# A change to a kernel

A Trainium2 kernel in Tile. Each change is traced through the code before it is run; then its result is given, and at the end why.

## The inputs

From the reference program:

~~~python
D_MODEL = 1024
BATCH = 1
SEQ = 2048
DEPTH = 2
GRID_W = 64
CTX_LEN = 256
N_MIXERS = 2
N_RWKV = (DEPTH + N_MIXERS - 1) // N_MIXERS
N_MLA = DEPTH // N_MIXERS
NORM_EPS = 1e-6
RWKV_HEAD = 64
RWKV_HEADS = D_MODEL // RWKV_HEAD
DECAY_LORA = 64
ICLR_LORA = 64
GN_EPS = 64e-5
N_DIR = 2
MLA_HEADS = 16
QK_NOPE = 64
QK_ROPE = 32
V_HEAD = 64
Q_LORA = 384
KV_LORA = 256
MLA_GATE = MLA_HEADS * V_HEAD
MLA_IN = Q_LORA + KV_LORA + QK_ROPE + MLA_GATE
ROPE_THETA = 10000.0
Q_BLOCK = 128
kernel_name = 'hybrid_rwkv7_mla_dit_prefix'
_drawn_inputs = setup_inputs
def setup_inputs(seed: int = 0) -> dict:
    key = jax.random.key(seed)
    ks = iter(jax.random.split(key, 40))
    nrm = lambda shape, scale: scale * jax.random.normal(next(ks), shape, jnp.float32)
    D, NR, NM = D_MODEL, N_RWKV, N_MLA
    return {
        'x': nrm((BATCH, SEQ, D), 1.0),
        'c': nrm((BATCH, D), 1.0),
        'ctx': nrm((BATCH, CTX_LEN, D), 1.0),
        'c_ctx': nrm((D,), 1.0),
        'norm_g': 1.0 + nrm((DEPTH, D), 0.05),
        'mod_w': nrm((DEPTH, D, 3 * D), 0.5 * D ** -0.5),
        'mod_b': nrm((DEPTH, 3 * D), 0.05),
        'rwkv_mu': jax.random.uniform(next(ks), (NR, 6, D), jnp.float32),
        'rwkv_w_in': nrm((NR, 4, D, D), D ** -0.5),
        'rwkv_w0': jax.random.uniform(next(ks), (NR, N_DIR, D), jnp.float32, -6.0, -1.0),
        'rwkv_w1': nrm((NR, N_DIR, D, DECAY_LORA), D ** -0.5),
        'rwkv_w2': nrm((NR, N_DIR, DECAY_LORA, D), 0.5 * DECAY_LORA ** -0.5),
        'rwkv_a0': nrm((NR, N_DIR, D), 0.1),
        'rwkv_a1': nrm((NR, N_DIR, D, ICLR_LORA), D ** -0.5),
        'rwkv_a2': nrm((NR, N_DIR, ICLR_LORA, D), 0.5 * ICLR_LORA ** -0.5),
        'rwkv_k_k': 0.85 + nrm((NR, D), 0.05),
        'rwkv_k_a': 1.0 + nrm((NR, D), 0.05),
        'rwkv_r_k': nrm((NR, RWKV_HEADS, RWKV_HEAD), 0.1),
        'rwkv_lnx_g': 1.0 + nrm((NR, D), 0.05),
        'rwkv_lnx_b': nrm((NR, D), 0.02),
        'rwkv_w_out': nrm((NR, D, D), D ** -0.5),
        'mla_w_in': nrm((NM, D, MLA_IN), D ** -0.5),
        'mla_q_norm_g': 1.0 + nrm((NM, Q_LORA), 0.05),
        'mla_w_qb': nrm((NM, Q_LORA, MLA_HEADS * (QK_NOPE + QK_ROPE)), Q_LORA ** -0.5),
        'mla_kv_norm_g': 1.0 + nrm((NM, KV_LORA), 0.05),
        'mla_w_kvb': nrm((NM, KV_LORA, MLA_HEADS * (QK_NOPE + V_HEAD)), KV_LORA ** -0.5),
        'mla_w_out': nrm((NM, MLA_GATE, D), MLA_GATE ** -0.5),
        'final_g': 1.0 + nrm((D,), 0.05),
    }
def setup_inputs(seed=0):
    import zlib
    import numpy as np
    out = dict(_drawn_inputs(seed))
    spreads = {}
    factors = {'ctx': 3.32,
     'c_ctx': 4.531,
     'norm_g': 3.912,
     'rwkv_w1': 8.0,
     'rwkv_w2': 8.0,
     'rwkv_a0': 8.0,
     'rwkv_k_k': 3.102,
     'rwkv_k_a': 3.37,
     'rwkv_lnx_g': 8.0,
     'rwkv_lnx_b': 8.0,
     'mla_q_norm_g': 8.0,
     'mla_w_qb': 4.229,
     'mla_kv_norm_g': 8.0}
    for name, (base, spread) in spreads.items():
        noise = np.random.default_rng([zlib.crc32(name.encode()), seed]).standard_normal(out[name].shape)
        drawn = base * np.exp(spread * noise) if base else spread * noise
        out[name] = __import__('jax').numpy.asarray(drawn.astype(out[name].dtype))
    for name, factor in factors.items():
        out[name] = (out[name] * factor).astype(out[name].dtype)
    return out
~~~

## The kernel

This version passes the check below. Parts that the changes do not touch are left out, as marked.

~~~python
import itertools
import math
from contextlib import ExitStack
import numpy as np
import concourse.bass as bass
import concourse.bacc as _bacc
import concourse.tile as _tile
from concourse import mybir
from concourse.bass_utils import run_bass_kernel_spmd
F32 = mybir.dt.float32
F32R = mybir.dt.float32r
AF = mybir.ActivationFunctionType
ALU = mybir.AluOpType
PSUM = bass.MemoryType.PSUM
DRAM = bass.MemoryType.DRAM
P = 128
D = 1024
KT = 8
NCTX = 256
SEQ = 2048
T = NCTX + SEQ
NH = 16
HD = 64
C = 32
# ... lines 25 to 29 left out
BLOCKS = [(0, NCTX)] + [(NCTX + 512 * i, 512) for i in range(4)]
# ... lines 31 to 50 left out
def _consts():
# ... lines 52 to 73 left out
    parts = {"ident": ident, "ind": ind.reshape(128, 256), "indt": indt.reshape(128, 1024), "indc": indc.reshape(128, 256), "smask": smask,
# ... lines 75 to 93 left out
def revlast(ap):
    step, n = ap.ap[-1]
# ... lines 96 to 100 left out
class Build:
# ... lines 102 to 105 left out
    def run(self, upto=99):
        nc, tc = self.nc, self.tc
        with ExitStack() as es:
            self.dp = es.enter_context(tc.tile_pool(name="dram", bufs=1, space=DRAM))
            self.cp = es.enter_context(tc.tile_pool(name="persist", bufs=1))
# ... lines 111 to 140 left out
    def params(self):
        nc, ins, cp = self.nc, self.ins, self.cp
# ... lines 143 to 160 left out
        with self.tc.tile_pool(name="pp_sb", bufs=2) as sp, self.tc.tile_pool(name="pp_ps", bufs=2, space=PSUM) as pp:
# ... lines 162 to 192 left out
    def mod_gen(self, groups, ahead, sp, pp, wtile, ptag, rtag):
        nc, ins, cp = self.nc, self.ins, self.cp
# ... lines 195 to 199 left out
        units = [(l, c0, w, n, kt, c) for l, c0, w, n in groups for kt in range(KT) for c in range(0, 4 * w, n)]
        ring = [chunk(*u) for u in units[:ahead]]
        yield
        for j, (l, c0, w, n, kt, c) in enumerate(units):
# ... lines 204 to 207 left out
                ps = pp.tile([P, 512], F32, name="ps_g", tag=ptag)
# ... lines 209 to 220 left out
                pt = pp.tile([P, 4, P], F32, name="ps_g", tag=ptag)
# ... lines 222 to 233 left out
        for l, mc in mcs.items():
# ... lines 235 to 237 left out
            B = cp.tile([P, KT, 2], F32, name=f"modB{l}")
# ... lines 239 to 248 left out
            pg = pp.tile([P, 512], F32, name="ps_g", tag=ptag)[0:16, 0:P]
# ... lines 250 to 279 left out
        ps = pp.tile([P, KT, 8], F32, name="ps_e", tag="ps_l")
# ... lines 281 to 355 left out
        for t0, _ in BLOCKS:
# ... lines 357 to 376 left out
        for eng, k0, k1 in ((nc.vector, 0, dv), (nc.gpsimd, dv, KT)):
# ... lines 378 to 427 left out
    def project_block(self, t0, W, bp, wp, tp, pp, ind, indt, smask, w2d, sol):
        nc, ins, col = self.nc, self.ins, self.col
        nch = W // C
        c0 = t0 // C
# ... lines 432 to 481 left out
        pss = pp.tile([P, 512], F32, name="ps_s", bufs=1)
# ... lines 483 to 526 left out
        pb = pp.tile([P, 512], F32, name="ps_s", bufs=1)
# ... lines 528 to 616 left out
        for _ in sh[0]:
# ... lines 618 to 621 left out
        for _ in range(depth):
# ... lines 623 to 661 left out
                ps = pp.tile([P, 512], F32, name="ps_g")[:, :GB]
# ... lines 663 to 677 left out
        for _ in mod:
            yield BREAK
    def presplit_wout(self):
# ... lines 681 to 683 left out
        with self.tc.tile_pool(name="sc_w", bufs=1, side="right") as fb:
# ... lines 685 to 764 left out
            pt = pp.tile([P, 2, FB], F32, name="ps_g")
# ... lines 766 to 778 left out
    def ro_out(self, fb, pp, st, ws):
# ... lines 780 to 792 left out
        for f in range(KT):
# ... lines 794 to 803 left out
            ps = pp.tile([P, 2, FB], F32, name="ps_g")
            for i in range(2):
                nc.tensor.matmul(ps[:, 1, i * P:(i + 1) * P], xi[:, i, c * P:(c + 1) * P], self.ident, is_transpose=True)
            for k, (hi, lo) in enumerate(w):
# ... lines 808 to 812 left out
            nc.scalar.copy(z, wide(ps[:, 1, :]))
# ... lines 814 to 824 left out
    def ro_norm(self, fb, pp, st):
        nc = self.nc
        na, nb = st["h"]
        sst = pp.tile([P, 2, FB], F32, name="ps_g")
# ... lines 829 to 832 left out
        pr = pp.tile([P, 2, FB], F32, name="ps_g")
        nc.tensor.matmul(pr[0:2, 0, 0:P], r, self.ident, start=True, stop=True)
        rb = fb.tile([2, P], F32, name="r_rb")
        nc.scalar.copy(rb, pr[0:2, 0, 0:P])
# ... lines 837 to 839 left out
    def readout_filler(self, fb, pp, order, mod):
# ... lines 841 to 845 left out
        next(mod)
        while len(self.ro_done) < 2 * len(todo):
            for _ in range(MU):
                next(mod, None)
            for g in list(post):
                if next(g, BREAK) == BREAK:
# ... lines 852 to 854 left out
            if out:
                st, g, _ = out[0]
                next(g)
                out[0][2] += 1
                last = out[0][2] == KT
                if last:
                    out.pop(0)
                    post.append(itertools.chain(g, self.ro_norm(fb, pp, st)))
                    done_o += 1
            for _ in range(2 if last else 1 if done_f else FF):
                if not feat:
                    break
                if feat[0][1] is None:
# ... lines 868 to 871 left out
                    next(feat[0][1])
# ... lines 873 to 876 left out
                next(feat[0][1])
                feat[0][2] += 1
                if feat[0][2] == KT:
                    for _ in mod:
                        pass
                    st = feat.pop(0)[0]
                    out.append([st, self.ro_out(fb, pp, st, ws), 0])
                    next(out[-1][1])
                    done_f += 1
            for _ in range(FS if done_f == 0 and started < 2 else 1):
                if not stats:
                    if started == len(todo) or self.now <= todo[started]["at"]:
                        break
                    stats.append([todo[started], self.ro_stats(fb, todo[started]), 0])
# ... lines 891 to 894 left out
                next(g)
                stats[0][2] += 1
                if c == 7:
                    feat.append([st, None, 0])
# ... lines 899 to 903 left out
    def solve_pool(self, es):
        self.svp = es.enter_context(self.tc.tile_pool(name="solve", bufs=1))
        self.Nd = [self.scr(f"Nd{i}", [32, P, 32]) for i in range(2)]
        self.TT = {}
    def solve(self, n):
# ... lines 909 to 918 left out
        for s in range(31):
            for eng, N, j0, j1 in ((nc.vector, Na, 0, min(s + 1, JS)), (nc.gpsimd, Nb, JS, s + 1)):
# ... lines 921 to 924 left out
                tmp = sp.tile([P, 160 if j0 == 0 else 176], F32, name="tmpa" if j0 == 0 else "tmpb")
                tv = tmp[:, :k * w].rearrange("p (j t) -> p j t", t=w)
# ... lines 927 to 943 left out
    def scan(self, upto):
# ... lines 945 to 947 left out
        with ExitStack() as top:
            top.enter_context(tc.manual_schedule(engines={mybir.EngineType.PE}))
            pg = top.enter_context(tc.tile_pool(name="fl_ps", bufs=2, space=PSUM))
            es = top.enter_context(ExitStack())
            bp = es.enter_context(tc.tile_pool(name="sc_big", bufs=1))
            sp = es.enter_context(tc.tile_pool(name="sc_sb", bufs=2))
            pp = es.enter_context(tc.tile_pool(name="sc_ps", bufs=2, space=PSUM))
# ... lines 955 to 976 left out
            def load_half(d, m):
                if m >= NCH // 2:
                    return
                B = BIG[d][m % 2]
                c0 = min(nat(d, 2 * m), nat(d, 2 * m + 1)) * 64
                for e in range(2):
                    r = slice(e * 64, (e + 1) * 64)
                    nc.sync.dma_start(B[r, e::2, 0, :], self.AR[d][:, r, c0:c0 + 128].rearrange("k p t -> p k t"))
            def load_kb(d, m):
                if m >= NCH // 2:
                    return
                c0 = min(nat(d, 2 * m), nat(d, 2 * m + 1)) * 64
                kb = sp.tile([P, 8, 128], F32, name="kbt", bufs=4)
                nc.sync.dma_start(kb, self.KB[d][:, :, c0:c0 + 128].rearrange("k p t -> p k t"))
# ... lines 991 to 997 left out
            def aa(d, i):
                if i >= NCH:
                    return
                B, k0 = big(d, i)
                ck = slice(k0, k0 + 64)
                kb = KBh[(d, i // 2)]
                with tc.high_priority(HP_AA):
                    ps = [pp.tile([P, 4, 64], F32, name="ps_aa", bufs=3) for _ in range(2)]
                    for p in range(8):
                        for e in range(2):
                            o, r = slice(64 * ((e + p + 1) % 2), 64 * ((e + p + 1) % 2) + 64), slice(64 * e, 64 * e + 64)
                            nc.tensor.matmul(ps[e][o, p // 2, :], kb[r, p, ck], B[r, 2 * p + e, 0, ck], start=True, stop=True)
                    for e in range(2):
                        r = slice(64, 128) if e == 0 else slice(0, 64)
                        for p0 in range(2):
                            o = slice(64 * ((e + p0 + 1) % 2), 64 * ((e + p0 + 1) % 2) + 64)
                            nc.vector.tensor_tensor(B[r, 2 * p0 + e::4, 0, ck], ps[e][o], amask[o, d:d + 1, :].to_broadcast([64, 4, 64]), ALU.mult)
            def tr(d, m, half):
# ... lines 1016 to 1018 left out
                with tc.high_priority(HP_AA):
# ... lines 1020 to 1022 left out
                    for c in range(2):
                        for e in range(2):
                            r = slice(64, 128) if e == 0 else slice(0, 64)
                            nc.scalar.copy(B[r, half * 8 + e:half * 8 + 8:2, 1, c * 64:(c + 1) * 64],
                                           pt[c * 64:(c + 1) * 64, :, e * 64:(e + 1) * 64])
            solve, TT = self.solve, self.TT
            X = {}
            def x_of(d, i):
                (B, k), S = big(d, i), SVU[d][i % 2]
                xp = pp.tile([P, 4, 64], F32, name="ps_xu", bufs=2)
                for h in range(NH):
                    r = slice(32 * (h % 4), 32 * (h % 4) + 32)
                    nc.tensor.matmul(xp[r, h // 4, :], B[:, h, 0, k:k + 32], S[:, h % 2, h // 2, :], start=True, stop=True)
                X[d] = sp.tile([P, 4, 64], F32, name="xs")
                nc.scalar.copy(X[d], xp)
            def u_of(d, i):
                S, tt, c = SVU[d][i % 2], TT[i // CPS], nat(d, i)
                up = pp.tile([P, 4, 64], F32, name="ps_xu", bufs=2)
                for h in range(NH):
                    cls, q = h % 4, h // 4
                    r = slice(32 * cls, 32 * cls + 32)
                    nc.tensor.matmul(up[r, q, :], tt[r, d, q, c % 4, :], X[d][r, q, :], start=True, stop=True)
                for cls in range(4):
                    e = cls % 2
                    ur = slice(96, 128) if e == 0 else slice(32, 64)
# ... lines 1048 to 1050 left out
                    else:
                        nc.scalar.copy(dst, up[32 * cls:32 * cls + 32, :, :])
            def s_of(d, i):
# ... lines 1054 to 1057 left out
                ps = pp.tile([P, 8, 64], F32, name="ps_s", bufs=1)
# ... lines 1059 to 1061 left out
                for e in range(2):
                    r = slice(e * 64, (e + 1) * 64)
                    nc.vector.tensor_tensor(nx[r, e, :, :], ps[r, :, :], self.EC[d][r, :, c:c + 1].to_broadcast([64, 8, 64]), ALU.mult)
            def y_of(d, i):
# ... lines 1066 to 1071 left out
                nc.scalar.copy(ys, yp)
                ylate.append(lambda: nc.scalar.dma_start(self.yd[c // 4][c % 4, d].rearrange("k t x -> (k t) x"), ys.rearrange("p q d -> p (q d)")))
# ... lines 1074 to 1083 left out
            def hp(fn, d, i):
# ... lines 1085 to 1087 left out
            def run_all(g):
                for _ in g:
                    pass
            def filler():
                with tc.tile_pool(name="sc_f", bufs=1, side="right") as fb:
                    yield from self.gate_filler(fb, pg, self.presplit_wout())
                with tc.tile_pool(name="sc_r", bufs=1, side="right") as fb:
# ... lines 1095 to 1104 left out
                    mod = self.mod_gen([(0, 2 * D, 256, D), (1, 0, 384, 1536), (1, 1536, 384, 1536)], 1, fb, pg,
                                       lambda: fb.tile([P, 2 * D], F32, name="modw", tag="f_w", bufs=2), "ps_g", {"tag": "f_w", "bufs": 2})
                    yield from self.readout_filler(fb, pg, order, mod)
            self.credit = 0.0
            fill = filler()
            def fillin(rate):
                self.credit = min(self.credit + rate, rate)
                while self.credit > 0:
                    c = next(fill, BREAK)
# ... lines 1114 to 1125 left out
            next(fill)
# ... lines 1127 to 1133 left out
            sol = iter(())
            for i in range(NCH + 1):
# ... lines 1136 to 1141 left out
                hp(x_of, 0, i)
                hp(s_of, 1, i - 1)
                tr(1, i // 2 + 1, i % 2)
                hp(u_of, 0, i)
                flush_y()
                hp(y_of, 1, i - 1)
                if i % 2:
                    load_kb(1, i // 2 + 2)
                next(sol, None)
                fillin(rate)
                aa(0, i + 1)
                hp(s_of, 0, i)
                next(sol, None)
                refill(1, i - 1)
                hp(x_of, 1, i)
                tr(0, i // 2 + 1, i % 2)
                fillin(rate)
                hp(u_of, 1, i)
                flush_y()
                hp(y_of, 0, i)
                next(sol, None)
                aa(1, i + 1)
                if cc == 1 and 1 < n + 1 < NSB:
                    self.load_tt(n + 1)
                if cc == 0:
                    run_all(sol)
                    sol = solve(n + 2) if n + 2 < NSB else iter(())
                next(sol, None)
            flush_y()
            self.now = 99
# ... lines 1172 to 1178 stand in the diff
    def gate_rows(self, pool, l, i, name):
        nc = self.nc
        g = pool.tile([P, D], F32, name=name, bufs=1)
        nc.sync.dma_start(g, self.gates[l][i:i + 1, :].to_broadcast([P, D]))
        nc.vector.tensor_scalar(g, g, 0.5, None, ALU.mult)
        return g
    def split(self, hi, lo, src, eng=None):
        nc = self.nc
        nc.scalar.copy(hi, src)
        (eng or nc.vector).tensor_tensor(lo, src, hi.bitcast(F32), ALU.subtract)
    MLA_BLOCKS = (BLOCKS[2], BLOCKS[3], BLOCKS[0], BLOCKS[1], BLOCKS[4])
    MLA_UNITS = ((0,), (4, 5), (3, 6), (2, 7), (1, 8))
    @staticmethod
    def units(ap, us):
        z = ap.rearrange("p (m t) -> p m t", t=256)
        return z[:, us[0]:us[-1] + 1:max(1, us[-1] - us[0]), :]
    def mla_in(self, bp, wp, tp, pp, ready):
# ... lines 1196 to 1205 left out
        self.split(kph, kpl, raw[:, :, 0:64], nc.gpsimd)
        plan = []
        for us in self.MLA_UNITS:
# ... lines 1209 to 1211 left out
            plan.append(lat + [("p", 0)] + ([("g", m) for m in range(KT)] if us[0] else []))
# ... lines 1213 to 1223 left out
        def load_h(us, lh, ll):
# ... lines 1225 to 1228 left out
            nc.sync.dma_start(half(rb[:, :W]), self.units(self.rbd.rearrange("(o n) t -> o (n t)", o=1), us).to_broadcast([P, len(us), 256]))
            for k in range(KT):
                hf = tp.tile([P, 512], F32, name="mt", bufs=8)
                for i, u in enumerate(us):
# ... lines 1233 to 1237 left out
                self.split(h[:, :W], l[:, :W], hf[:, :W])
                lh.append(h)
                ll.append(l)
                yield
        def norm(kind, acc, xc, us, W):
# ... lines 1243 to 1251 left out
            def store():
                for i, u in enumerate(us):
                    nc.sync.dma_start(self.latd[:, o:o + nk, 256 * u:256 * u + 256], xc[:, :nk, 256 * i:256 * i + 256])
            late.append(store)
        ws = itertools.chain([next(ws)], ws)
        nxt = [], []
        for k, _ in enumerate(load_h(self.MLA_UNITS[0], *nxt)):
            if k in (7,):
                yield BREAK
        for j, (us, pl) in enumerate(zip(self.MLA_UNITS, plan)):
# ... lines 1262 to 1265 left out
            for i, (kind, m) in enumerate(pl):
                if i + 1 == len(pl) and j + 1 < len(plan):
                    nxt = [], []
                    for _ in load_h(self.MLA_UNITS[j + 1], *nxt):
                        pass
                M = 64 if kind == "p" else P
                hi, lo = (kph, kpl) if kind == "p" else next(ws)
# ... lines 1273 to 1278 left out
                if kind in lats:
# ... lines 1280 to 1290 left out
                    if m == nk - 1:
                        late.append(lambda a=(kind, acc, xc, us, W): norm(*a))
                elif kind == "p":
                    kp = [tp.tile([P, 512], F32, name="mt", bufs=8) for _ in range(2)]
                    if not us[0]:
                        for u in range(2):
                            nc.scalar.copy(kp[u][0:16, :W], ps[32 * u:32 * u + 16, :W])
                    else:
                        self.rope_pair([half(z[0:16, :W]) for z in kp], [half(ps[0:16, :W]), half(ps[32:48, :W])],
                                       [[self.units(self.rope[i][32 * u:32 * u + 16, :], xu) for i in range(2)] for u in range(2)],
                                       [half(tp.tile([P, 512], F32, name="mt", bufs=8)[0:16, :W]) for _ in range(2)])
                    def store(kp=kp, us=us, W=W):
                        for u in range(2):
                            nc.sync.dma_start(self.units(self.kpe[16 * u:16 * u + 16, :], us), half(kp[u][0:16, :W]))
                    late.append(store)
                else:
# ... lines 1307 to 1309 left out
                    def store(th=th, m=m, xu=xu, W=W):
                        nc.sync.dma_start(self.units(self.mG[m], xu), half(th[:, :W]))
                    late.append(store)
# ... lines 1313 to 1315 left out
    def rope_pair(self, out, x, cs, tmp):
        nc = self.nc
        (c0, s0), (c1, s1) = cs
        nc.vector.tensor_tensor(out[0], x[0], c0, ALU.mult)
        nc.vector.tensor_tensor(tmp[0], x[1], s1, ALU.mult)
        nc.vector.tensor_tensor(out[1], x[0], s0, ALU.mult)
        nc.vector.tensor_tensor(tmp[1], x[1], c1, ALU.mult)
        nc.gpsimd.tensor_tensor(out[0], out[0], tmp[0], ALU.subtract)
        nc.gpsimd.tensor_tensor(out[1], out[1], tmp[1], ALU.add)
    def mla_weights(self, bp):
# ... lines 1326 to 1333 left out
        for k in range(3):
            for c, parts in ((slice(0, D), ((0, 64),)), (slice(D, 12 * P), ((64, 16), (80, 16)))):
                raw = bp.tile([P, D], F32, name="wraw", bufs=2)
                o = 0
                for m0, n in parts:
                    nc.sync.dma_start(raw[:, o:o + NH * n].rearrange("p (h m) -> p h m", m=n), wq[k][:, :, m0:m0 + n])
                    o += NH * n
                self.split(wqh[:, k, c], wql[:, k, c], raw[:, :o], nc.gpsimd)
                yield
        for k in range(2):
            for u in range(2):
                rv = bp.tile([P, D], F32, name="wraw", bufs=2)
# ... lines 1346 to 1352 stand in the diff
        def flush():
            todo, late[:] = list(late), []
            for fn in todo:
                fn()
        def tmp():
            return tp.tile([P, 512], F32, name="mt", bufs=8)
        def two(src, W, eng=None):
            h, l = (hp.tile([P, 512], F32R, name="mr", bufs=10)[:, :W] for _ in range(2))
            self.split(h, l, src[:, :W], eng)
            return h, l
        def load(t0, W, res):
            for m in (3, 4, 0, 1, 2) if t0 else (3, 4):
                xc = tmp()
# ... lines 1366 to 1369 left out
                self.split(h[:, :W], l[:, :W], xc[:, :W], nc.vector if m % 2 else nc.gpsimd)
                res[m] = (h, l)
                yield
        def mm3(ps, w, x, W):
            for k, (h, l) in enumerate(x):
# ... lines 1375 to 1377 left out
                nc.tensor.matmul(ps, lo, h[:, :W], start=False, stop=k == len(x) - 1)
        nxt = {}
        for _ in load(*self.MLA_BLOCKS[0], nxt):
            pass
        for j, (t0, W) in enumerate(self.MLA_BLOCKS):
            cur, nxt = nxt, {}
            vx, qx = [cur[3], cur[4]], [cur[m] for m in range(3) if m in cur]
            pre = iter(())
# ... lines 1386 to 1392 stand in the diff
                if not t0:
                    next(pre, None)
                pair = two(ps, W)
                for i, z in enumerate(pair):
                    nc.scalar.dma_start(self.kn[i, p, :, t0:t0 + W].bitcast(F32), z.bitcast(F32))
            for i in range(W // P):
                for n in range(2):
                    ps = pp.tile([P, 512], F32, name="ps_a")
                    for k in range(2):
                        a, b = (z[:, i * P:(i + 1) * P] for z in vx[k])
                        x, y = wkh[:, k, 1, n * 512:(n + 1) * 512], wkl[:, k, 1, n * 512:(n + 1) * 512]
                        nc.tensor.matmul(ps, a, x, start=k == 0, stop=False)
                        nc.tensor.matmul(ps, a, y, start=False, stop=False)
                        nc.tensor.matmul(ps, b, x, start=False, stop=k == 1)
                    flush()
                    vt = tmp()
                    (nc.vector.tensor_copy if n else nc.scalar.copy)(vt, ps)
# ... lines 1410 to 1421 stand in the diff
                        for i, z in enumerate(pair):
                            nc.sync.dma_start(self.qn[i, u, :, xs].bitcast(F32), z.bitcast(F32))
                    late.append(store)
                elif u % 2 == 0:
                    p1 = ps
                else:
                    g = (u - 8) // 2
                    qo = [tmp(), tmp()]
                    self.rope_pair([z[:, :W] for z in qo], [p1[:, :W], ps[:, :W]], [[r[:, xs] for r in self.rope]] * 2,
                                   [tmp()[:, :W] for _ in range(2)])
                    pairs = [two(z, W, nc.gpsimd) for z in qo]
                    def store(g=g, xs=xs, pairs=pairs):
                        for i in range(2):
                            for s in range(2):
                                nc.sync.dma_start(self.qr[8 * g:8 * g + 8, s, 16 * i:16 * i + 16, xs].bitcast(F32), pairs[i][s].bitcast(F32))
# ... lines 1437 to 1444 stand in the diff
        self.kn = self.scrr("kn", [2, KT, P, T])
        self.kpe = self.scr("kpe", [32, T])
        self.V = self.scr("V", [T, D])
        self.mG = self.scr("mG", [KT, P, SEQ])
        self.latd = self.scr("latd", [P, 5, T])
        fill = itertools.chain(fill, [None])
        busy = [True]
        def step():
            c = next(fill)
            if c is None:
                busy[0] = False
            return c
        def ready(us):
            need = {n for u in us for n in (2 * u, 2 * u + 1)}
            while not need <= self.ro_done:
                step()
        with ExitStack() as es:
            cp = es.enter_context(tc.tile_pool(name="ml_c", bufs=1))
            pp = es.enter_context(tc.tile_pool(name="ml_ps", bufs=4, space=PSUM))
            self.m_ones = cp.tile([P, P], F32, name="m_ones")
            nc.vector.memset(self.m_ones, 1.0)
            self.rope = [cp.tile([P, SEQ], F32, name=f"m_rope{i}") for i in range(2)]
            for i in range(2):
                nc.sync.dma_start(self.rope[i], ins["rope"][i])
            wes = es.enter_context(ExitStack())
            prep = None
            bp = es.enter_context(tc.tile_pool(name="ml_big", bufs=1))
            tp = es.enter_context(tc.tile_pool(name="ml_t", bufs=2))
            def weights():
                return self.mla_weights(wes.enter_context(tc.tile_pool(name="ml_wq", bufs=1, side="right")))
            with tc.tile_pool(name="ml_w", bufs=1) as wp:
                credit = 0.0
                for c in self.mla_in(bp, wp, tp, pp, ready):
                    if busy[0]:
                        credit = min(credit + 1.6 * c, 10.0)
                        while credit > 0 and busy[0]:
                            r = step()
                            credit = 0.0 if r in (BREAK, None) else credit - r
                    elif prep is None:
                        prep = weights()
                    else:
                        next(prep, None)
            while busy[0]:
                step()
# ... lines 1489 to 1495 stand in the diff
        NK = T // P
        QG = 512
        NP, NG = NH // 2, SEQ // QG
        WC = 3
        with ExitStack() as es:
            cp = es.enter_context(tc.tile_pool(name="at_c", bufs=1))
            bp = es.enter_context(tc.tile_pool(name="at_k", bufs=2))
            es2 = es.enter_context(ExitStack())
            rp = es2.enter_context(tc.tile_pool(name="at_r", bufs=1))
# ... lines 1505 to 1511 stand in the diff
            idr = rp.tile([P, P], F32R, name="a_idr")
            nc.vector.tensor_copy(idr, self.ident)
            zms = [rp.tile([P, 4, P], F32R, name=f"zm{i}") for i in range(2)]
            for z in zms:
                nc.gpsimd.memset(z.bitcast(F32), 0.0)
# ... lines 1517 to 1528 stand in the diff
                gs = slice(g * QG, (g + 1) * QG)
                qnh, qnl, qr1, qr2 = (qp.tile([P, QG], F32R, name=n, bufs=2 if n == "qnl" else 3) for n in ("qnh", "qnl", "qr1", "qr2"))
                for i, z in enumerate((qnh, qnl)):
                    nc.sync.dma_start(z.bitcast(F32), self.qn[i, p, :, gs].bitcast(F32))
                nc.sync.dma_start(qr1.bitcast(F32), self.qr[2 * p:2 * p + 2, :, :, gs].rearrange("h s r t -> (h s r) t").bitcast(F32))
# ... lines 1534 to 1561 stand in the diff
                for h2 in range(2):
                    o = 32 + 64 * h2
                    (nc.vector.tensor_copy if h2 else nc.scalar.copy)(qr2[o:o + 1, :], pz[o:o + 1, :])
            def scores(kt, q, k):
                ks = slice(kt * P, (kt + 1) * P)
                ps = pp.tile([P, 2, QG], F32, name="ps_s", bufs=2)
                units = ((k[1], q[0], 64), (k[0], q[1], 64), (kr1, q[2], 64), (k[0], q[0], 64), (kr2, q[3], 33))
                for i, (x, y, n) in enumerate(units):
                    for h2 in range(2):
                        r = slice(64 * h2, 64 * h2 + n)
                        nc.tensor.matmul(ps[:, h2, :], x[r, ks], y[r, :], start=i == 0, stop=i == 4)
                pt = tp.tile([P, 2, QG], F32, name="pt", bufs=9)
                nc.scalar.activation(pt, ps, AF.Exp, scale=SCALE)
                return pt
            def add(st, eng, j, *pts):
                for pt in pts:
                    a = st["acc"].get(j)
                    if a is None:
                        a = st["acc"][j] = tp.tile([P, 2, QG], F32, name=f"acc{j}", bufs=2 - j)
                        st["first"][j] = pt
                    elif j in st["first"]:
                        eng.tensor_tensor(a, st["first"].pop(j), pt, ALU.add)
                    else:
                        eng.tensor_tensor(a, a, pt, ALU.add)
            def av(st, n):
                for _ in range(n):
                    kt, pt = st["pend"].pop(0)
                    for h2 in range(2):
                        hs = slice(h2 * 64, (h2 + 1) * 64)
                        nc.tensor.matmul(st["po"][hs, :], st["v"][:, kt, hs], pt[:, h2, :], start=kt == 0, stop=kt == NK - 1)
            def scaled(st):
                ot = st["ot"] = tp.tile([P, QG], F32, name="ot")
                nc.vector.tensor_tensor(ot, st["po"], st["gt"], ALU.mult)
            def sums(st):
                p, g = st["pg"]
                a = st["acc"][0]
                psm = pp.tile([P, 512], F32, name="ps_p", bufs=3)
                for h2 in range(2):
                    nc.tensor.matmul(psm[h2 * 64:(h2 + 1) * 64, :], ones, a[:, h2, :], start=True, stop=True)
                ri = tp.tile([P, QG], F32, name="ri", bufs=1)
# ... lines 1602 to 1604 left out
                (nc.sync if (p, g) != (NP - 1, NG - 1) else nc.gpsimd).dma_start(self.oT[p, :, g * QG:(g + 1) * QG], ot)
            W = {}
            def wout_split(ks):
                w = ins["mla_w_out"][0]
                dst = {}
                if 0 in ks:
                    h, l = (bp.tile([P, T], F32R, name=n) for n in ("knh", "knl"))
                    u = bp.tile([P, NK, P], F32R, name="av").rearrange("p k d -> p (k d)")
                    for i in range(2):
                        dst[i] = h[:, i * D:(i + 1) * D], l[:, i * D:(i + 1) * D]
                    dst[2] = u[:, 0:D], u[:, D:2 * D]
                for k in ks:
                    hi, lo = W[k] = dst.get(k) or (wl[:, k - WC, 0, :], wl[:, k - WC, 1, :])
# ... lines 1618 to 1640 stand in the diff
            wg = iter(())
            for i, (p, g) in enumerate(work):
                q, k, v = nq, kv, kv[2]
                gt = tp.tile([P, QG], F32, name="gt")
                nc.sync.dma_start(gt, self.mG[p, :, g * QG:(g + 1) * QG])
                st = {"pg": (p, g), "v": v, "gt": gt, "pend": [], "first": {}, "acc": {}}
                bg = iter(())
                if i + 1 < len(work):
                    if g + 1 == NG:
                        kv = nkv
                    nq = fq
                    bg = prepass(nq, kv)
                for kt in range(NK):
                    pt = scores(kt, q, k)
                    st["pend"].append((kt, pt))
                    if kt not in (10, 11, 12):
                        add(st, nc.gpsimd, 0, pt)
                    next(bg, None)
                    if kt == 1:
                        if prev:
                            av(prev, 6)
                            scaled(prev)
                            next(bg, None)
                        if i + 2 < len(work):
                            fq = load_q(*work[i + 2])
                    if kt == 2 and g == 0:
                        if p + 1 < NP:
                            nkv = load_pair(p + 1)
                            if p + 2 == NP:
                                wg = wout_split(range(WC, KT))
                        else:
                            for _ in wg:
                                pass
                            wg = wout_split(range(WC))
                    if kt >= 3:
                        next(wg, None)
                    if kt == 7:
                        if prev:
                            sums(prev)
                        st["po"] = pp.tile([P, QG], F32, name="ps_o")
                        av(st, 6)
                        next(bg, None)
                    if kt == 13:
                        add(st, nc.vector, 1, *(x[1] for x in st["pend"] if x[0] in (10, 11, 12)))
                        av(st, 6)
                        next(bg, None)
                nc.gpsimd.tensor_tensor(st["acc"][0], st["acc"][0], st["acc"][1], ALU.add)
                for _ in bg:
                    pass
# ... lines 1690 to 1693 left out
            for _ in wg:
                pass
            es2.close()
            if upto < 7:
                return
            tp = es.enter_context(tc.tile_pool(name="fi_t", bufs=2, reuse_waits="tile"))
            pp = es.enter_context(tc.tile_pool(name="fi_ps", bufs=2, space=PSUM))
            self.finish(tp, pp, W)
    def finish(self, tp, pp, W):
# ... lines 1703 to 1707 left out
        def load(q0):
            x1 = tp.tile([P, 2, KT, P], F32, name="fx1")
            o = []
            for f in range(KT):
# ... lines 1712 to 1715 left out
                self.split(oh, ol, a, nc.gpsimd)
                o.append((oh, ol))
# ... lines 1718 to 1721 left out
        for q0 in range(0, SEQ, NB):
# ... lines 1723 to 1727 left out
            for i in range(2):
                ts = slice(i * P, (i + 1) * P)
                for n in range(2):
                    sl = slice(n * 512, (n + 1) * 512)
# ... lines 1732 to 1747 left out
                for n in range(2):
                    sl = slice(n * 512, (n + 1) * 512)
                    nc.vector.scalar_tensor_tensor(xt[:, i, sl], xt[:, i, sl], r, fg[:, sl], ALU.mult, ALU.mult)
                    nc.sync.dma_start(self.out[0, q0 + i * P:q0 + (i + 1) * P, sl], xt[:, i, sl])
def kernel(**inputs):
    nc = _bacc.Bacc("TRN2", target_bir_lowering=False, num_devices=1)
    ins = {n: nc.dram_tensor(n, s, F32, kind="ExternalInput").ap() for n, s in _SHAPES.items()}
    extra = {"consts": _CONST, "rope": _ROPE}
    for n, a in extra.items():
        ins[n] = nc.dram_tensor(n, a.shape, F32, kind="ExternalInput").ap()
# ... lines 1758 to 1766 left out
~~~

## The check

Each version is built for the chip and then run in the instruction-level simulator with its race detector on. The run must end, and the outputs must be finite and agree with the reference within bounds. A version can fail by a data race, a semaphore race, a deadlock, NaN or inf, wrong values, a read of memory that it has not written, or a refusal by the build. The simulator fills memory that was never written with NaN and refuses most reads of bytes that still belong to an earlier tile. Tile gives a tile its slot at its first write; tiles of one tag take their slots in the order in which the code first writes them, while other ready work may be reordered; a deadlock over slots is found when the kernel is built.

## Change 1, to the kernel above

~~~diff
--- before.py
+++ after.py
@@ -1172,7 +1172,7 @@
             es.close()
             self.sv.close()
             if upto >= 5:
-                self.mla_project(fill)
+                self.mla_project(fill, pg)
             else:
                 run_all(fill)
     fill_rate = (3.8, 7.5)
@@ -1346,7 +1346,7 @@
                 nc.sync.dma_start(rv.rearrange("p (h m) -> p h m", m=64), wk[k, u])
                 self.split(wkh[:, k, u, :], wkl[:, k, u, :], rv, nc.gpsimd)
                 yield
-    def mla_heads(self, bp, tp, pp, hp):
+    def mla_heads(self, bp, tp, pp, hp, pg):
         nc = self.nc
         wqh, wql, wkh, wkl = self.mw
         late = []
@@ -1386,7 +1386,10 @@
             if j + 1 < len(self.MLA_BLOCKS):
                 pre = load(*self.MLA_BLOCKS[j + 1], nxt)
             xs = slice(t0 - NCTX, t0 - NCTX + W)
+            first = iter(())
             for p in range(8):
+                if p == 2 and j + 1 == len(self.MLA_BLOCKS):
+                    first = self.at_first(hp, pg, tmp)
                 ps = pp.tile([P, 512], F32, name="ps_a")
                 c = slice(p * P, (p + 1) * P)
                 mm3(ps[:, :W], lambda k: (wkh[:, k, 0, c], wkl[:, k, 0, c]), vx, W)
@@ -1410,12 +1413,14 @@
                     def store(vt=vt, i=i, n=n, t0=t0):
                         nc.sync.dma_start(self.V[t0 + i * P:t0 + (i + 1) * P, n * 512:(n + 1) * 512], vt)
                     late.append(store)
+                    next(first, None)
             for u in range(12 if t0 else 0):
                 ps = pp.tile([P, 512], F32, name="ps_a")
                 c = slice(u * P, (u + 1) * P) if u < 8 else slice((8 + (u - 8) // 2 + 2 * (u % 2)) * P, (9 + (u - 8) // 2 + 2 * (u % 2)) * P)
                 mm3(ps[:, :W], lambda k: (wqh[:, k, c], wql[:, k, c]), qx, W)
                 flush()
                 next(pre, None)
+                next(first, None)
                 if u < 8:
                     pair = two(ps, W)
                     def store(u=u, xs=xs, pair=pair):
@@ -1437,8 +1442,10 @@
                     late.append(store)
             for _ in pre:
                 pass
+            for _ in first:
+                pass
         flush()
-    def mla_project(self, fill):
+    def mla_project(self, fill, pg):
         nc, ins, tc = self.nc, self.ins, self.tc
         self.qn = self.scrr("qn", [2, KT, P, SEQ])
         self.qr = self.scrr("qr", [NH, 2, 32, SEQ])
@@ -1489,7 +1496,44 @@
             for _ in prep or weights():
                 pass
             with tc.tile_pool(name="ml_h", bufs=1) as hp:
-                self.mla_heads(bp, tp, pp, hp)
+                self.mla_heads(bp, tp, pp, hp, pg)
+    def maxima(self, qnh, qr1, knh, kr1, mx, z, bank):
+        nc = self.nc
+        units = [[(t, j * 512, 512)] for t in range(4) for j in range(4)]
+        units += [[(t, 2048, 256), (t + 1, 2048, 256)] for t in (0, 2)]
+        for n, parts in enumerate(units):
+            ps = [bank() for _ in range(2)]
+            for o, (t, k0, kw) in enumerate(parts):
+                for x, y, st in ((qnh, knh, True), (qr1, kr1, False)):
+                    for h2 in range(2):
+                        r = slice(64 * h2, 64 * h2 + 64)
+                        nc.tensor.matmul(ps[h2][:, o * kw:(o + 1) * kw], x[r, t * P:(t + 1) * P], y[r, k0:k0 + kw], start=st, stop=not st)
+            for h2 in range(2):
+                t = parts[0][0]
+                if len(parts) == 1:
+                    nc.vector.tensor_reduce(mx[:, h2, t, n % 4:n % 4 + 1], ps[h2], mybir.AxisListType.X, ALU.max)
+                else:
+                    nc.vector.tensor_reduce(mx[:, h2, t:t + 2, 4], ps[h2].rearrange("p (t k) -> p t k", t=2), mybir.AxisListType.X, ALU.max)
+            yield
+        nc.vector.tensor_reduce(z, mx, mybir.AxisListType.X, ALU.max, negate=True)
+        yield
+    def at_first(self, ep, pg, tmp):
+        nc = self.nc
+        kr1 = ep.tile([P, T], F32R, name="e_kr")
+        for c0 in range(0, T, 512):
+            c = slice(c0, min(T, c0 + 512))
+            kf = tmp()[:, 0:c.stop - c0]
+            for r in range(4):
+                nc.sync.dma_start(kf[32 * r:32 * r + 32, :], self.kpe[:, c])
+            nc.scalar.copy(kr1[:, c], kf)
+        knh = ep.tile([P, T], F32R, name="e_kn")
+        qnh, qr1 = (ep.tile([P, 512], F32R, name=n) for n in ("e_qn", "e_qr"))
+        mx = ep.tile([P, 2, 4, 5], F32, name="e_mx")
+        self.z0 = self.cp.tile([P, 4, 2], F32R, name="z0")
+        nc.sync.dma_start(qnh.bitcast(F32), self.qn[0, 0, :, 0:512].bitcast(F32))
+        nc.sync.dma_start(qr1.bitcast(F32), self.qr[0:2, :, :, 0:512].rearrange("h s r t -> (h s r) t").bitcast(F32))
+        nc.sync.dma_start(knh.bitcast(F32), self.kn[0, 0].bitcast(F32))
+        return self.maxima(qnh, qr1, knh, kr1, mx, self.z0.rearrange("p t h -> p h t"), lambda: pg.tile([P, 512], F32, name="ps_g"))
     def attention(self, upto):
         nc, ins, tc = self.nc, self.ins, self.tc
         self.oT = self.scr("oT", [KT, P, SEQ])
@@ -1505,7 +1549,7 @@
             qp = es2.enter_context(tc.tile_pool(name="at_q", bufs=2))
             tp = es2.enter_context(tc.tile_pool(name="at_t", bufs=2))
             pp = es2.enter_context(tc.tile_pool(name="at_ps", bufs=1, space=PSUM))
-            es2.enter_context(tc.manual_schedule(engines={mybir.EngineType.PE, mybir.EngineType.DVE}))
+            es2.enter_context(tc.manual_schedule(engines={getattr(mybir.EngineType, e) for e in ("PE", "DVE", "Activation", "Pool", "SP")}))
             wl = cp.tile([P, KT - WC, 2, D], F32R, name="a_wl")
             ones = rp.tile([P, 64], F32, name="a_ones")
             nc.vector.memset(ones, 1.0)
@@ -1517,12 +1561,15 @@
             zms = itertools.cycle(zms)
             kr1 = rp.tile([P, T], F32R, name="a_kr1")
             kr2 = rp.tile([P, T], F32R, name="a_kr2")
-            def load_pair(p):
+            def load_pair(p, step=T, mid=lambda c0: None):
                 knh = bp.tile([P, T], F32R, name="knh")
                 knl = bp.tile([P, T], F32R, name="knl")
                 v = bp.tile([P, NK, P], F32, name="av")
-                for i, z in enumerate((knh, knl)):
-                    nc.sync.dma_start(z.bitcast(F32), self.kn[i, p].bitcast(F32))
+                for c0 in range(0, T, step):
+                    c = slice(c0, min(T, c0 + step))
+                    for i, z in enumerate((knh, knl)):
+                        nc.sync.dma_start(z[:, c].bitcast(F32), self.kn[i, p, :, c].bitcast(F32))
+                    mid(c0)
                 nc.sync.dma_start(v, self.V[:, p * P:(p + 1) * P].rearrange("(k p) d -> p k d", p=P))
                 return knh, knl, v
             def load_q(p, g):
@@ -1534,28 +1581,15 @@
                 for h2 in range(2):
                     nc.sync.dma_start(qr2[64 * h2:64 * h2 + 32, :].bitcast(F32), self.qr[2 * p + h2, 0, :, gs].bitcast(F32))
                 return qnh, qnl, qr1, qr2
-            def prepass(q, k):
+            def prepass(q, k, early=None):
                 qnh, _, qr1, qr2 = q
                 z = next(zms)
-                mx = tp.tile([P, 2, 4, 5], F32, name="mx")
-                units = [[(t, j * 512, 512)] for t in range(4) for j in range(4)]
-                units += [[(t, 2048, 256), (t + 1, 2048, 256)] for t in (0, 2)]
-                for n, parts in enumerate(units):
-                    ps = [pp.tile([P, 512], F32, name="ps_p", bufs=3) for _ in range(2)]
-                    for o, (t, k0, kw) in enumerate(parts):
-                        for x, y, st in ((qnh, k[0], True), (qr1, kr1, False)):
-                            for h2 in range(2):
-                                r = slice(64 * h2, 64 * h2 + 64)
-                                nc.tensor.matmul(ps[h2][:, o * kw:(o + 1) * kw], x[r, t * P:(t + 1) * P], y[r, k0:k0 + kw], start=st, stop=not st)
-                    for h2 in range(2):
-                        t = parts[0][0]
-                        if len(parts) == 1:
-                            nc.vector.tensor_reduce(mx[:, h2, t, n % 4:n % 4 + 1], ps[h2], mybir.AxisListType.X, ALU.max)
-                        else:
-                            nc.vector.tensor_reduce(mx[:, h2, t:t + 2, 4], ps[h2].rearrange("p (t k) -> p t k", t=2), mybir.AxisListType.X, ALU.max)
-                    yield
-                nc.vector.tensor_reduce(z[:, :, 32::64].rearrange("p t h -> p h t"), mx, mybir.AxisListType.X, ALU.max, negate=True)
-                yield
+                if early is not None:
+                    nc.vector.tensor_copy(z[:, :, 32::64], early.bitcast(F32))
+                else:
+                    mx = tp.tile([P, 2, 4, 5], F32, name="mx")
+                    yield from self.maxima(qnh, qr1, k[0], kr1, mx, z[:, :, 32::64].rearrange("p t h -> p h t"),
+                                           lambda: pp.tile([P, 512], F32, name="ps_p", bufs=3))
                 pz = pp.tile([P, 512], F32, name="ps_p", bufs=3)
                 for t in range(4):
                     nc.tensor.matmul(pz[:, t * P:(t + 1) * P], z[:, t, :], idr, start=True, stop=True)
@@ -1618,23 +1652,29 @@
                     for c in (slice(0, 512), slice(512, D)):
                         raw = tp.tile([P, 512], F32, name="wraw")
                         nc.sync.dma_start(raw, w[k * P:(k + 1) * P, c])
-                        yield
+                        for _ in range(3):
+                            yield
                         self.split(hi[:, c], lo[:, c], raw, nc.gpsimd)
                         yield
-            for c0 in range(0, T, 512):
+            def load_kr(c0):
                 c = slice(c0, min(T, c0 + 512))
                 kf = tp.tile([P, 2, QG], F32, name="kf", tag="pt", bufs=9)[:, 0, 0:c.stop - c0]
                 for r in range(4):
                     nc.sync.dma_start(kf[32 * r:32 * r + 32, :], self.kpe[:, c])
-                self.split(kr1[:, c], kr2[:, c], kf, nc.gpsimd)
-            for h2 in range(2):
-                o = 32 + 64 * h2
-                nc.gpsimd.memset(kr2[o:o + 1, :].bitcast(F32), 1.0)
+                self.split(kr1[:, c], kr2[:, c], kf)
+                for h2 in range(2):
+                    o = 32 + 64 * h2
+                    nc.gpsimd.memset(kr2[o:o + 1, c].bitcast(F32), 1.0)
             work = [(p, g) for p in range(NP) for g in range(NG)]
-            kv = load_pair(0)
-            nq = load_q(*work[0])
+            first = []
+            def mid(c0):
+                if c0 == 0:
+                    first.append(load_q(*work[0]))
+                load_kr(c0)
+            kv = load_pair(0, 512, mid)
+            nq = first[0]
             fq = load_q(*work[1])
-            for _ in prepass(nq, kv):
+            for _ in prepass(nq, kv, self.z0):
                 pass
             prev = None
             nkv = None
~~~

### Trace

1. The hunks in order.
 - `mla_project(fill, pg)` passes on the PSUM pool `fl_ps` (2 slots).
 - `mla_heads` gains `pg`. In the last block `first = self.at_first(hp, pg, tmp)` starts at p == 2. It is stepped in the V loop and the u loop, and then drained.
 - `maxima` is the old prepass body with its banks passed in.
 - `at_first` adds `e_kr`, `e_kn`, `e_qn`, `e_qr`, `e_mx` in `ml_h`, `z0` in the persist pool, and DMA reads of kpe, qn, qr, kn.
 - `manual_schedule` in attention grows from PE and DVE to PE, DVE, Activation, Pool and SP.
 - `load_pair` loads in column pieces with a callback.
 - `prepass` may take its maxima from `z0`.
 - `wout_split` puts three yields between the load of `raw` and its split.
 - kr1/kr2 are built per piece, with the subtract on the vector engine and the ones-row memset per piece.

2. `pg`: it was entered on `top`, and the `mla_project` call stands after `es.close()`, still within that `with`. The filler is drained by `while busy[0]: step()` before `mla_heads`. Each unit takes two [128,512] F32 tiles, 2 KiB each, one bank apiece, so it fills both slots. The next unit waits for two vector reductions that were traced earlier. No cycle here.

3. DRAM sources of `at_first`, called at j = 4, p = 2. Is kn[0,0] whole? Its last piece (t0 = 1792) is stored directly at p = 0 of the same block, and the other four blocks came earlier. qn[0,0,:,0:512] comes from t0 = 256, which is j = 3, u = 0; that deferred store runs in the flush at u = 1. qr[0:2] belongs to g = 0, appended at u = 9 and flushed at u = 10. Only g = 1 (heads 8 to 15, u = 11) is still deferred at p = 2, and it is not read. kpe is stored in `mla_in`, whose tail is left out; attention has always read the same tensor. The sources are written before the reads.

4. Values. Units 0..15 fill columns j of mx[:, h2, t], units 16 and 17 fill column 4 for tiles t, t+1. That makes 2×4×5 cells, all written. The steps are 16 + 2 + 1 = 19; the V loop offers 4×2 = 8 and the u loop 12, so 20. `z0` viewed as "p h t" matches the [P,2,4] reduction, and `z[:, :, 32::64]` is [P,4,2], columns 32 and 96, matching `early`. kr1 is the same rounding copy of kpe as in attention. The memset of partitions 32 and 96 of kr2 comes after the subtract of the same piece, a dependency that Tile tracks. The values agree.

5. `tmp` slots in `at_first`: five `mt` tiles out of 8. At p = 2 the deferred store holds `pairs` from `mr`, not an `mt` tile, so these five can cycle after their scalar copies. The space of `ml_h` grows by 9216·2 + 2048·2 + 160 = 22688 bytes per partition. Its total cannot be formed from the printed lines.

6. The manual schedule. All five engines now keep the order of the code in attention. A cycle needs an instruction that waits for a slot whose release lies later in the code, with something in between depending on it. `qnl` has `bufs=2 if n == "qnl" else 3`. The load `fq = load_q(*work[i + 2])` is traced at kt == 1 of item i. Live then are qnl(i), qnl(i+1) and the new qnl(i+2): three tiles on two slots. qnl(i) is read as `q[1]` in `(k[0], q[1], 64)` of `scores`, through kt = 17. So the SP DMA of qnl(i+2) waits for scores(17) of item i, and every SP DMA traced after it waits as well. The Trainium skill's DMA page says that semaphore waits for a DMA are made on the issuing sequencer before dispatch, so a blocked head does hold that queue.

7. Does a held SP queue matter in ordinary items, e.g. i = 0? Behind qnl(2) stand the rest of load_q(2) and load_pair(1). The pair is first needed by the prepass run in item 3. The next `gt` is used only one item later by `scaled`. An output store in `sums(prev)` is held, but `ot` has two slots and the next `ot` is written at kt = 1 of the next item, into the other one. None of these is awaited by item i's own scores, so early items progress.

8. Now i = 24, i.e. p = 6, g = 0. At kt = 1 load_q(26) is traced, 26 < 32, and its qnl needs the slot of qnl(24). At kt = 2, `p + 2 == NP` gives 8 == 8, so `wg = wout_split(range(WC, KT))`. At kt = 3 the first `next(wg, None)` traces `nc.sync.dma_start(raw, ...)` on SP, behind qnl(26). The yields take up kt = 3, 4, 5. At kt = 6 `self.split(hi[:, c], lo[:, c], raw, nc.gpsimd)` traces `nc.scalar.copy(hi, src)` on Activation, which needs that raw.

9. Does PE reach scores(17) without this copy? `ps_s` has two buffers. Exp(6) precedes the copy, so scores(7) and scores(8) get the slots of tiles 5 and 6. Exp(7) stands after the copy on Activation, now in code order. scores(9) needs the slot of tile 7, which only Exp(7) releases. The cycle is therefore: scores(9..17) on PE → Exp(7) → scalar copy → raw DMA → qnl(26) DMA on SP → release of qnl(24) → scores(17). Three extra yields only shift the copy from kt = 4 to kt = 6; it still falls before kt = 17.

10. Could any other order break it? Before the change SP and Activation were outside the manual set, so the raw load could be issued ahead of the held qnl load. With "SP" and "Activation" named, that freedom is gone. No third qnl slot exists, and qnl(25) is needed until the end of item 25. The cycle does not depend on timing.

11. Weighing: the early maxima, the DRAM reads and the pieces of kr1/kr2 hold. The one fault found is the slot cycle at work item 24, certain in code order and met when the schedule is built, before any simulation. The forecast is a deadlock over the `qnl` slot, with SP, Activation and PE waiting on each other.

Verdict before the run: it deadlocks (chance of passing: 6 in 100).

### Result

The version deadlocked.

~~~text
DeadlockException: Deadlock detected!
Tile qnl_55444 (needed by I-55448, InstDMACopy from kernel.py::1579) is waiting for a slot of tag 'qnl' (without tag= or offset=, a tile's tag is its name) of pool 'at_q' (bufs=2); all of that tag's slots are held by qnl_54502, qnl_54973.
Tile ps_s_55646 (needed by I-55647, InstMatmult from kernel.py::1606) is waiting for a slot of tag 'ps_s' (without tag= or offset=, a tile's tag is its name) of pool 'at_ps' (bufs=2); all of that tag's slots are held by ps_s_55572, ps_s_55624.
If the tiles on a line above must be live at the same time, raise bufs= for their tag or give some of them another tag.
  line 1799, in kernel: with _tile.TileContext(nc) as tc:
~~~

## Trying a fix

Steps 6 to 9 found it: `qnl_55444` is item 26's tile, `qnl_54502` and `qnl_54973` those of items 24 and 25, and `ps_s_55646` is scores(9). The repair traces `load_q` after scores(17), so SP's slot wait only looks back; item 28 repeats the pattern.

~~~diff
--- before.py
+++ after.py
@@ -1702,6 +1702,4 @@
                             scaled(prev)
                             next(bg, None)
-                        if i + 2 < len(work):
-                            fq = load_q(*work[i + 2])
                     if kt == 2 and g == 0:
                         if p + 1 < NP:
@@ -1725,4 +1723,6 @@
                         av(st, 6)
                         next(bg, None)
+                if i + 2 < len(work):
+                    fq = load_q(*work[i + 2])
                 nc.gpsimd.tensor_tensor(st["acc"][0], st["acc"][0], st["acc"][1], ALU.add)
                 for _ in bg:
~~~

The raw loads of items 24 to 31 no longer stand behind a `qnl` load whose slot is freed later in the code. `fq` is first taken at the next item's start, so its values do not change. No slot or byte is added. The prefetch has less lead, and a fault in the simulation that the deadlock hid, in `at_first` or the pieces of `kr2`, remains possible but was not found by reading. Chance of passing: 85 in 100.

The patched version passed the check.

The pass confirms that tracing `load_q` after scores(17) ends the deadlock and that nothing behind it fails the check; the patched version was not run on a chip. The patch cures the fault for the check and keeps the change whole. It gives up only the early place of the `qnh` load: in the changed version the other loads of `load_q` already stood at or behind the `qnl` wait for scores(17). By the yields, the items among 24 to 31 that trace raw loads are 24, 25, 26, 28 and 29.

## Why change 1 failed

The deciding rule is in the code: `manual_schedule` now names "Activation" and "SP", so those queues keep the order in which the code traces them. A slot wait whose release comes later in that order blocks whatever the queue holds behind it. The kernel before the change named only PE and DVE, so the raw load could be issued ahead of the held `qnl` load.

On a chip. The build stops while the instructions are being ordered, so no program exists and nothing reaches a chip.

The trace in hindsight. The forecast was right, by the true cause. Steps 6, 8 and 9 decided it. One detail of step 9 is false: it speaks of three extra yields, but the diff puts three yields in place of one, so two are extra; its shift of the copy from kt = 4 to kt = 6 is right, and the cycle stands. Step 7's claim that early items progress agrees with the message: the distance from the waiting `qnl` to the held `ps_s` tiles fits only an item that traces both `load_pair` and `wout_split`, which is item 24. Step 5 left the space total open; the patched version adds no tile and passed, so the space holds. That pass also bears out steps 2 to 5 under the checker. The trace named no second fault, and the run showed none.

To carry over. When a change adds engines to `manual_schedule`, check each first write of a tile, a prefetch above all, whose tag has fewer slots than tiles live at its place in the code. Then follow what stands behind the held instruction on its queue to see whether the slot's own release needs it.
